# A change to a kernel

A Trainium2 kernel in raw Bass. Each change is traced through the code before it is run; then its result is given, and at the end why.

## The inputs

From the reference program:

~~~python
D_MODEL = 1024
BATCH = 1
SEQ = 256
DEPTH = 2
GRID_W = 64
CTX_LEN = 256
D_MIX = D_MODEL
HEAD_DIM = 64
ATT_W = D_MIX // 2
N_HEADS = ATT_W // HEAD_DIM
N_KV_HEADS = 2
GQA_GROUP = N_HEADS // N_KV_HEADS
KV_W = N_KV_HEADS * HEAD_DIM
CONV_W = D_MIX // 4
FOUR_W = D_MIX - ATT_W - CONV_W
FOUR_HEADS = 4
FOUR_HEAD_DIM = FOUR_W // FOUR_HEADS
CONV_K = 31
WINDOW = 128
BLOCK = 128
ROPE_BASE = 10000.0
EPS = 1e-6
NEG_INF = -1e30
SPLITS = (ATT_W, KV_W, KV_W, ATT_W, CONV_W, CONV_W, CONV_W, FOUR_W, FOUR_W)
IN_W = ATT_W + 2 * KV_W + ATT_W + 3 * CONV_W + 2 * FOUR_W
DEPTH_2 = 1
ROPE_THETA = 10000.0
RMS_EPS = 1e-6
Q_BLOCK = 128
A_HEADS = 8
A_KV_HEADS = 2
IDX_HEADS = 4
IDX_DIM = 64
TOPK_MAX = 256
B_PATTERNS = ((128, 1), (512, 4), (2048, 16))
B_N_GROUPS = 3
B_HEADS = 8
MEM_LEN = 256
M_HEADS = 4
M_HEAD_DIM = 128
BRANCH_WIDTH = 512
N_BRANCHES = 3
MOE_GROUPS = 4
EXPERTS_PER_GROUP = 4
N_EXPERTS = 16
MOE_TOPK = 2
EXPERT_HIDDEN = 512
IN_WIDTH = 6212
def setup_inputs(seed=0):
    out = dict(first_inputs(seed))
    for name, value in second_inputs(seed + 1).items():
        if name != "x":
            out[name + "_2"] = value
    return out
def setup_inputs(seed=0):
    import zlib
    import numpy as np
    out = dict(_drawn_inputs(seed))
    spreads = {}
    factors = {'attn_sink': 8.0,
     'conv_b': 3.333,
     'conv_ln_g': 4.75,
     'conv_ln_b': 3.989,
     'b_four': 4.503,
     'g_mem_2': 8.0,
     'b_gate_2': 2.725,
     'b_group_2': 29.84,
     'b_sub_2': 43.792,
     'g_final_2': 7.774,
     'g_ffn_2': 6.942}
    for name, (base, spread) in spreads.items():
        noise = np.random.default_rng([zlib.crc32(name.encode()), seed]).standard_normal(out[name].shape)
        drawn = base * np.exp(spread * noise) if base else spread * noise
        out[name] = jnp.asarray(drawn.astype(out[name].dtype))
    for name, factor in factors.items():
        out[name] = (out[name] * factor).astype(out[name].dtype)
    return out
~~~

## The kernel

This version passes the check below. Parts that the changes do not touch are left out, as marked.

~~~python
from contextlib import ExitStack
import numpy as np
import concourse.bass as bass
from concourse import mybir
ALU = mybir.AluOpType
ACT = mybir.ActivationFunctionType
AX = mybir.AxisListType
F32 = mybir.dt.float32
P = 128
D = 1024
KT = D // P
SEQ = 256
TT = SEQ // P
# ... lines 14 to 22 left out
IN1 = 20
AQ, AK, AV, IQ, IK, BQ, BK, BV, MQ = 0, 4, 5, 6, 8, 9, 21, 33, 45
IN2 = 49
MK, MV = IN2, IN2 + 4
# ... lines 27 to 32 stand in the diff
SLOTS = 6
BASE = PADDED // UNIT
PAIR_UNITS = 12
PAIRS = N_EXP // 2
# ... lines 37 to 70 left out
def constants():
    f = np.float32
    c0, c1, c2 = np.zeros((P, N_C0), f), np.zeros((P, N_C1), f), np.zeros((P, N_C2), f)
# ... lines 74 to 114 left out
def build(nc, w_stream, x_in, mem_in, cols_in, wfour_in, wsmall_in, c0_in, c1_in, c2_in, out):
    ctx = ExitStack()
    with ctx:
        def sb(name, shape):
            return ctx.enter_context(nc.sbuf_tensor(name, shape, F32))
        def sem(name):
            return ctx.enter_context(nc.semaphore(name))
        ring = sb("ring", [P, SLOTS, UNIT, KT * P])
        X = sb("X", [P, 2, KT, SEQ])
        H = sb("H", [P, 2, KT, SEQ])
        PR = sb("PR", [P, 2 * IN1, SEQ])
        UN = sb("UN", [P, 4352])
        Y = sb("Y", [P, 16, SEQ])
        RS = sb("RS", [P, 512])
        RI = sb("RI", [P, 512])
        MOD = sb("MOD", [P, DEPTH, ADA, 2])
        GS = sb("GS", [P, KT, 2])
        SC = sb("SC", [P, KT, 2])
# ... lines 133 to 136 left out
        S = sb("S", [P, 2, 772])
# ... lines 138 to 140 left out
        c0 = sb("c0", [P, N_C0])
# ... lines 142 to 177 left out
        MK1 = E1[:, 6800:6832].rearrange("p (t n) -> p t n", t=TT)
        CN = E1[:, 6832:6840]
        lin = [ctx.enter_context(nc.psum_tensor(f"lin{i}", [P, 512], F32)) for i in range(2)]
        aux = [ctx.enter_context(nc.psum_tensor(f"aux{i}", [P, 512], F32)) for i in range(2)]
# ... lines 182 to 189 stand in the diff
        bias_ready, probs_ready, sink_in = (sem(n) for n in ("bias_ready", "probs_ready", "sink_in"))
        silu_c, sinks_ready, pads_ready = sem("silu_c"), sem("sinks_ready"), sem("pads_ready")
        sq_ready, sq_used = sem("sq_ready"), sem("sq_used")
        dve_step = sem("dve_step")
        roped, conv_done, conv_sq, conv_norm, conv_act = (
            sem(n) for n in ("roped", "conv_done", "conv_sq", "conv_norm", "conv_act"))
        idx_mask, merged, gains_ready = sem("idx_mask"), sem("merged"), sem("gains_ready")
        NORMS = ["l0", "l1", "fin1", "mix", "mem", "ffn", "fin2"]
        normed = {n: sem(f"normed_{n}") for n in NORMS}
        shifted = {n: sem(f"shifted_{n}") for n in ("l0", "l1")}
        route_a, route_b, places_from = sem("route_logits"), sem("route_exp"), sem("places_from")
        rows_turned = sem("rows_turned")
        (e_first, e_third, e_silu, e_hidden, e_turned, e_hid_in, e_gathered, e_te_in, e_y, e_y_lo, e_y_hi, e_sel, e_sw,
         e_swt, e_swt_in, e_out, e_added, pairs_in) = (sem(n) for n in (
             "e_first", "e_third", "e_silu", "e_hidden", "e_turned", "e_hid_in", "e_gathered", "e_te_in", "e_y", "e_y_lo",
             "e_y_hi", "e_sel", "e_sw", "e_swt", "e_swt_in", "e_out", "e_added", "pairs_in"))
        def col(name, i=0, n=1):
            a = COL[name][0] + i
            return cols[:, a:a + n]
# ... lines 209 to 257 left out
        turn = {}
# ... lines 259 to 262 left out
        def _(pe):
            mm, tr = nc.tensor.matmul, nc.tensor.transpose
            at = {"lin": 0, "aux": 0, "block": 0, "sq": 0, "owed": 0, "open": 0}
            def lin_bank(key=None):
                n = at["lin"]
                if n >= 2:
                    pe.wait_ge(lin_taken, n - 1)
                at["lin"] += 1
                if key is not None:
                    turn[key] = n
                return lin[n % 2]
            def aux_bank(key=None):
                n = at["aux"]
                if n >= 2:
                    pe.wait_ge(aux_taken, n - 1)
# ... lines 278 to 281 left out
            def frees(m):
                if at["owed"]:
                    at["owed"] -= 1
                    m.then_inc(unit_free, 1)
            def unit_of_weights():
                u = at["block"] // UNIT
                at["block"] += UNIT
                at["owed"], at["open"] = at["owed"] + at["open"], 0
                pe.wait_ge(unit_in[u % SLOTS], 16 * (u // SLOTS + 1))
                return ring[:, u % SLOTS, :, :].rearrange("p b (k n) -> p (b k) n", n=512)
# ... lines 292 to 299 left out
            def product(dst, rhs, wait_k=None):
                w = block_of_weights()
                for k in range(KT):
                    if wait_k:
                        wait_k(k)
                    m = mm(dst, w[:, k, :], rhs(k), start=k == 0, stop=k == KT - 1)
                    if k < KT - 1:
                        frees(m)
                return m
            def mean_square(name, ns):
                bank = lin_bank(name)
                for k in range(KT):
                    pe.wait_ge(sq_ready, at["sq"] * KT + k + 1)
# ... lines 313 to 334 stand in the diff
                for j in range(3):
                    if j:
                        pe.wait_ge(rows_turned, 2 * layer + j)
                    q = slice(32 * j, 32 * j + 2)
                    for r in range(2):
                        for c in range(4):
                            t = 12 * r + 4 * j + c
                            m = tr(bank[:, 2 * t:2 * t + 2], S[q, r, 1 + c * P:1 + (c + 1) * P], t0("ident")[q, 32 * j:32 * j + 2])
                    if j < 2:
                        m.then_inc(rows_turned, 1)
                m.then_inc(lin_ready, 1)
            def rotate(key, src, n_done):
                pe.wait_ge(lin_taken, n_done + 1)
                mm(aux_bank(("rot", key))[:, 0:SEQ], cb[:, 0:P], src, start=True, stop=True).then_inc(aux_ready, 1)
            def turn_tile(key, n_done, v, n):
                pe.wait_ge(lin_taken, n_done + 1)
                bank = aux_bank(("turn", key))
                for j in range(n):
                    m = tr(bank[:, j * P:(j + 1) * P], SQ[:, v % 2, j * P:(j + 1) * P], t0("ident"))
                m.then_inc(aux_ready, 1)
            def attention(name):
                items = STAGES[name]
                for i in range(len(items) + 2):
# ... lines 358 to 367 left out
                    if 1 <= i <= len(items):
# ... lines 369 to 371 left out
                        for j in range(nk):
# ... lines 373 to 375 left out
                            if j % 4 == 3 or j == nk - 1:
                                m.then_inc(lin_ready, 1)
                        T_LAST[g] = at["lin"] - 1
                    if i >= 2:
                        it, g = items[i - 2], first[name] + i - 2
                        pe.wait_ge(lin_taken, T_LAST[g] + 1)
# ... lines 382 to 384 left out
                        for j, v in enumerate(it["vs"]):
                            m = mm(bank[:, 0:v.shape[-1]], PT[:, g % 2, j * P:(j + 1) * P], v, start=j == 0, stop=j == nk - 1)
                        m.then_inc(aux_ready, 1)
            def outputs_turned(name, key, base, ns):
                pe.wait_ge(aux_taken, V_TURN[first[name] + len(STAGES[name]) - 1] + 1)
                for j in range(4):
                    bank = aux_bank((key, j))
# ... lines 392 to 401 stand in the diff
                if layer:
                    mean_square(L, 2)
                later, v = None, 0
                for t in range(IN1):
                    both = layer == 0 or t in (KK, VV)
                    n = 512 if both else 256
                    bank = lin_bank((L, t))
                    product(bank[:, 0:n], (lambda k: H[:, 0:2, k, :]) if both else (lambda k: H[:, 0, k, :]),
                            (lambda k: pe.wait_ge(shifted[L], 2 * k + 2)) if t == 0 else None).then_inc(lin_ready, 1)
                    if later:
                        later()
                        later = None
                    if t == KK or QQ <= t < FU:
                        later = lambda t=t: rotate((L, t), P1[:, t, 0, :], turn[L, t])
# ... lines 416 to 421 stand in the diff
                for t in range(2):
                    m = mm(bank[:, 0:n], t0("ones_c"), CV[:, t, 0:ns, :], start=t == 0, stop=t == 1)
                m.then_inc(aux_ready, 1)
                pe.wait_ge(aux_taken, turn["turn", (L, FU + 1)] + 1)
                for s in range(ns):
                    for f in range(2):
                        bank = aux_bank((L, "dft", s, f))
                        for t in range(TT):
                            m = mm(bank[:, :], FT[:, s * TT + t, f * P:(f + 1) * P], t1(f"dft{t}"), start=t == 0, stop=t == 1)
# ... lines 431 to 433 left out
                for t in range(2):
                    m = mm(bank[:, 0:n], t0("ones_c"), SQ[:, t, 0:n], start=t == 0, stop=t == 1)
                m.then_inc(lin_ready, 1)
                for f in range(2):
                    pe.wait_ge(aux_taken, turn[L, "dft", ns - 1, f] + 1)
                    bank = aux_bank((L, "mix", f))
                    mm(bank[:, 0:n], t1("bc"), CS[:, f, 0:ns, 0:256], start=True, stop=False)
                    mm(bank[:, 0:n], t1("bs"), CS[:, f, 0:ns, 256:512], start=False, stop=True).then_inc(aux_ready, 1)
                pe.wait_ge(aux_taken, turn[L, "mix", 1] + 1)
                for t in range(2):
                    bank = aux_bank((L, "four", t))
# ... lines 445 to 452 stand in the diff
                pe.wait_ge(aux_taken, turn[(L, "o"), 3] + 1)
# ... lines 454 to 472 stand in the diff
                    later = lambda t=t: rotate(("in2", t), PR[:, AT[t], :], turn["in2", t])
                    ropes += 1
                if t == BQ:
                    bank = aux_bank("iw")
                    for tt in range(TT):
                        for k in range(KT):
                            m = mm(bank[:, 4 * tt:4 * tt + 4], H[:, 0, k, tt * P:(tt + 1) * P], wsmall[:, k, 20:24],
                                   start=k == 0, stop=k == KT - 1)
                    m.then_inc(aux_ready, 1)
                if t == BQ + 2:
                    pe.wait_ge(roped, 5 * DEPTH + 8)
                    for tt in range(TT):
                        s, w = IDX_TURN + tt, P * (tt + 1)
                        pe.wait_ge(scores_taken, s - 1)
                        for h in range(4):
                            r = slice(h % 2 * HD, h % 2 * HD + HD)
                            a = h % 2 * 512 + h // 2 * w
# ... lines 490 to 508 stand in the diff
            attention("b")
            outputs_turned("b", "ob", 2, 1)
            attention("m")
            outputs_turned("m", "om", 0, 1)
            for mp in range(4):
                for t in (2 * mp, 2 * mp + 1):
                    for b in range(3):
                        bank = lin_bank(("gate", t, b))
                        product(bank[:, 0:SEQ], lambda k: H[:, 0, k, :]).then_inc(lin_ready, 1)
                if mp == 0:
                    pe.wait_ge(aux_taken, turn["om", 3] + 1)
# ... lines 520 to 534 left out
            for tt in range(TT):
                for k in range(KT):
                    pe.wait_ge(normed["ffn"], k + 1)
# ... lines 538 to 540 left out
            for tt in range(TT):
                for half in range(2):
# ... lines 543 to 545 left out
                    m.then_inc(lin_ready, 1)
# ... lines 547 to 553 left out
            mm(bank[:, 32:48], one, MK1[:, 1, :], start=False, stop=True).then_inc(aux_ready, 1)
# ... lines 555 to 562 left out
            def scatter(i):
                pe.wait_ge(e_y_lo, i + 1)
                pe.wait_ge(e_y_hi, i + 1)
                pe.wait_ge(e_swt_in, i + 1)
                for q in range(4):
                    if q >= 2:
                        pe.wait_ge(e_added, 4 * i + q - 1)
                    for b in range(2):
                        a = 2 * q + b
                        m = mm(sc[:, 1, q % 2 * 512 + b * SEQ:q % 2 * 512 + (b + 1) * SEQ], YS[:, a * P:(a + 1) * P], SWT,
                               start=True, stop=True)
                    m.then_inc(e_out, 1)
            pe.wait_ge(aux_taken, at["aux"])
            pe.wait_ge(lin_taken, at["lin"])
# ... lines 577 to 582 left out
            with pe.Fori(0, n_pairs) as i:
# ... lines 584 to 587 left out
                def both(bank, left, n_k, j0, done):
                    for half in range(n_k // 4):
                        w = [unit(j0 + 2 * half + x) for x in range(2)]
                        for k in range(4):
                            for x in range(2):
                                c = slice(x * CAP, (x + 1) * CAP)
                                last = 4 * half + k == n_k - 1
                                m = mm(bank[c, :], left[:, 4 * half + k, c], w[x][:, k, :], start=half + k == 0, stop=last)
                                if not (last and x == 1):
                                    frees(m)
                        at["owed"] += 2
                    m.then_inc(done, 1)
# ... lines 600 to 607 stand in the diff
                for k in range(4):
                    m = tr(aux[0][:, k * P:(k + 1) * P], HS[:, k * P:(k + 1) * P], t0("ident"))
                m.then_inc(e_turned, 1)
                pe.wait_ge(e_hid_in, i + 1)
# ... lines 612 to 625 left out
            for k in range(KT):
                pe.wait_ge(sq_ready, at["sq"] * KT + k + 1)
                m = mm(bank[:, 0:SEQ], t0("ones_d"), SQ[:, k % 2, 0:SEQ], start=k == 0, stop=k == KT - 1)
                m.then_inc(lin_ready if k == KT - 1 else sq_used, 1)
        @block.sync
        def _(sp):
            def load(u, slot):
                src = w_stream[u] if isinstance(u, int) else w_stream[bass.ds(u, 1)].rearrange("u p b n -> (u p) b n")
                sp.dma_start(ring[:, slot, :, :], src).then_inc(unit_in[slot], 16)
# ... lines 635 to 651 left out
            sp.wait_ge(normed["fin2"], KT)
            sp.dma_start(out, H[:, 0, :, :]).then_inc(out_s, 16)
            sp.wait_ge(out_s, 16)
        @block.scalar
        def _(act):
            fn = nc.scalar.activation
            at = {"lin": 0, "sq": 0}
            def take():
                n = at["lin"]
# ... lines 661 to 675 stand in the diff
                sinks = sum(x["sink"] is not None for n_, its in STAGES.items() for x in its if first[n_] < first[name])
                for i in range(len(items) + 1):
                    if i < len(items):
                        it, g = items[i], first[name] + i
# ... lines 680 to 685 left out
                        p = S[:, g % 2, lo:1 + it["w"]]
                        fn(p, p, ACT.Exp, bias=ST[:, g % 4, 1:2], scale=it["scale"],
                           accum_out=ST[:, g % 4, 2:3]).then_inc(probs_ready, 1)
                    if i >= 1:
                        it, g = items[i - 1], first[name] + i - 1
                        if g >= 2:
                            act.wait_ge(aux_ready, V_TURN[g - 2] + 1)
                        for a in range(0, it["w"], 512):
                            b = min(a + 512, it["w"])
# ... lines 695 to 727 stand in the diff
                    bank = take()[:, 0:n * SEQ]
                    if t == VV or FU <= t < GA:
                        if v >= 2:
                            act.wait_ge(aux_ready, turn["turn", (L, FU + v - 3 if v > 2 else VV)] + 1)
                        fn(SQ[:, v % 2, 0:n * SEQ], bank, ACT.Copy).then_inc(lin_taken, 1)
                        v += 1
# ... lines 734 to 756 stand in the diff
                        act.wait_ge(aux_ready, turn["turn", ("in2", turned[v - 2])] + 1)
                    fn(SQ[:, v % 2, 0:SEQ], bank, ACT.Copy).then_inc(lin_taken, 1)
                    v += 1
                else:
                    fn(PR[:, AT[t], :], bank, ACT.Copy).then_inc(lin_taken, 1)
            for name in "abm":
                attention(name)
            for t in range(KT):
                for b in range(3):
                    fn(PR[:, 3 * t + b, :], take()[:, 0:SEQ], ACT.Sigmoid, bias=col("b_gate", b * KT + t)).then_inc(lin_taken, 1)
            squares("ffn", lambda k: X[:, 0, k, :], 1, lambda k: act.wait_ge(aux_taken, turn["out2", k] + 1))
            for tt in range(TT):
                for half in range(2):
                    fn(TK[:, tt, 512 * half:512 * half + 512], take()[:, :], ACT.Copy).then_inc(lin_taken, 1)
            act.wait_ge(route_a, 1)
            for tt in range(TT):
                r = RO[:, tt, :]
                fn(r[:, 44:48], r[:, 0:4], ACT.Exp, bias=r[:, 24:25], accum_out=r[:, 25:26])
                fn(r[:, 26:27], r[:, 27:28], ACT.Exp, bias=r[:, 28:29]).then_inc(route_b, 1)
            act.wait_ge(pairs_in, 1)
            n_pairs = act.value_load(NP[0:1, 0:1], min_val=PAIRS, max_val=PAIRS * PASSES)
            def gathered(n):
                for half in range(2):
                    act.wait_ge(e_gathered, 2 * n + half + 1)
                    fn(TE[:, 4 * half:4 * half + 4, :].rearrange("p k n -> p (k n)"), sc[:, 0, half * 512:(half + 1) * 512],
                       ACT.Copy).then_inc(e_te_in, 1)
            gathered(0)
            with act.Fori(0, n_pairs) as i:
                act.wait_ge(e_first, i + 1)
                fn(SG, lin[0][:, :], ACT.Silu).then_inc(e_silu, 1)
                gathered(i + 1)
                act.wait_ge(e_turned, i + 1)
                fn(HT.rearrange("p k n -> p (k n)"), aux[0][:, :], ACT.Copy).then_inc(e_hid_in, 1)
                act.wait_ge(e_y, 2 * i + 1)
                fn(YS[:, 0:512], aux[1][:, :], ACT.Copy).then_inc(e_y_lo, 1)
            act.wait_ge(e_added, 4 * n_pairs + 4)
            for k in range(KT):
                if k >= 2:
                    act.wait_ge(sq_used, (KT - 1) * at["sq"] + k - 1)
                fn(SQ[:, k % 2, 0:SEQ], X[:, 0, k, :], ACT.Square).then_inc(sq_ready, 1)
            act.wait_ge(lin_ready, at["lin"] + 1)
            fn(RS[:, 0:SEQ], lin[0][:, 0:SEQ], ACT.Sqrt, bias=col("eps")).then_inc(lin_taken, 1)
        @block.gpsimd
        def _(pool):
# ... lines 801 to 804 left out
            for name in ("l0", "l1"):
                for i, it in enumerate(STAGES[name]):
# ... lines 807 to 809 left out
                    nc.gpsimd.tensor_copy(S[:, g % 2, 0:1], SK[:, it["sink"]:it["sink"] + 1]).then_inc(sink_in, 1)
        @block.vector
        def _(dve):
            v = nc.vector
            at = {"aux": 0, "step": 0}
            def step(ins):
                at["step"] += 1
                ins.then_inc(dve_step, 1)
                return at["step"]
            def after(n):
                dve.wait_ge(dve_step, n)
            def take(key=None):
                n = at["aux"]
                assert key is None or turn[key] == n, (key, turn[key], n)
                at["aux"] += 1
                dve.wait_ge(aux_ready, n + 1)
                return aux[n % 2]
            def norm(name, src, dst, gain, ns):
                n = ns * SEQ
                dve.wait_ge(lin_taken, turn[name] + 1)
                after(step(v.reciprocal(RI[:, 0:n], RS[:, 0:n])))
                for k in range(KT):
                    for s in range(ns):
                        v.scalar_tensor_tensor(out=dst(k, s), in0=src(k, s), scalar=gain(k, s), in1=RI[:, s * SEQ:(s + 1) * SEQ],
                                               op0=ALU.mult, op1=ALU.mult).then_inc(normed[name], 1)
                dve.wait_ge(normed[name], ns * KT)
            def modulation(layer):
                dve.wait_ge(lin_taken, turn["mod", layer] + 1)
                for s in range(2):
                    n = step(v.tensor_tensor(MOD[:, layer, :, s], MOD[:, layer, :, s], col(f"b_ada{layer}", 0, ADA), ALU.add))
                return n
# ... lines 841 to 855 left out
            def attention(name):
                items = STAGES[name]
                for i in range(len(items) + 2):
                    if i < len(items):
# ... lines 860 to 868 left out
                        v.tensor_scalar(st[:, 1:2], st[:, 0:1], -it["scale"], None, ALU.mult).then_inc(bias_ready, 1)
                    if i >= 2:
# ... lines 871 to 875 left out
                        v.tensor_scalar(it["o"], bank[:, 0:it["o"].shape[-1]], st[:, 3:4], None, ALU.mult).then_inc(aux_taken, 1)
            dve.wait_ge(cols_in_s, 16)
            v.tensor_scalar(SK[:, :], col("sink", 0, 16), float(HD) ** 0.5, None, ALU.mult).then_inc(sinks_ready, 1)
            n_mod = modulation(0)
            for layer in range(DEPTH):
                L = f"l{layer}"
# ... lines 882 to 884 left out
                if layer == 0:
                    dve.wait_ge(x_in_s, 16)
                norm(L, lambda k, s: X[:, s, k, :], lambda k, s: H[:, s, k, :], lambda k, s: GS[:, k, s:s + 1], 2)
                dve.wait_ge(lin_taken, turn[L, CA + 1] + 1)
# ... lines 889 to 893 left out
                def conv(n_taps):
                    for _ in range(min(n_taps, len(taps))):
# ... lines 896 to 900 left out
                        else:
                            ins = v.scalar_tensor_tensor(out=CV[:, t, 0:ns, :], in0=u, scalar=w, in1=CV[:, t, 0:ns, :],
# ... lines 903 to 907 left out
                for t in [KK, VV, QQ, QQ + 1, QQ + 2, QQ + 3, FU, FU + 1]:
                    conv(7)
                    if t == VV:
                        bank = take(("turn", (L, t)))
                        v.tensor_copy(VT.rearrange("p t n -> p (t n)"), bank[:, :]).then_inc(aux_taken, 1)
                    elif t >= FU:
                        bank = take(("turn", (L, t)))
                        v.tensor_copy(FT[:, 0:2 * ns, (t - FU) * P:(t - FU + 1) * P],
                                      bank[:, 0:n].rearrange("p (j n) -> p j n", n=P)).then_inc(aux_taken, 1)
                    else:
                        dve.wait_ge(lin_taken, turn[L, t] + 1)
# ... lines 919 to 921 left out
                for t in range(2):
                    ins = v.tensor_tensor(CV[:, t, 0:ns, :], CV[:, t, 0:ns, :], bank[:, 0:n].rearrange("p (s n) -> p s n", s=ns), ALU.subtract)
                ins.then_inc(aux_taken, 1)
                dve.wait_ge(aux_taken, at["aux"])
                for t in range(2):
                    ins = v.tensor_tensor(SQ[:, t, 0:n].rearrange("p (s n) -> p s n", s=ns), CV[:, t, 0:ns, :], CV[:, t, 0:ns, :], ALU.mult)
                ins.then_inc(conv_sq, 1)
                for s in range(ns):
                    for f in range(2):
                        v.tensor_copy(CS[:, f, s, :], take((L, "dft", s, f))[:, :]).then_inc(aux_taken, 1)
                dve.wait_ge(lin_taken, turn[L, "var"] + 1)
                after(step(v.reciprocal(RI[:, 0:n], RS[:, 0:n])))
                for t in range(2):
                    ins = v.tensor_tensor(CV[:, t, 0:ns, :], CV[:, t, 0:ns, :], RI[:, 0:n].rearrange("p (s n) -> p s n", s=ns), ALU.mult)
                ins.then_inc(conv_norm, 1)
                for f in range(2):
                    v.tensor_copy(FF[:, f, 0:ns, :], take((L, "mix", f))[:, 0:n].rearrange("p (s n) -> p s n", s=ns)).then_inc(aux_taken, 1)
                dve.wait_ge(lin_taken, turn[L, GF + 1] + 1)
                for t in range(2):
                    bank = take((L, "four", t))
                    v.scalar_tensor_tensor(out=YB[:, 6 + t, 0:ns, :], in0=bank[:, 0:n].rearrange("p (s n) -> p s n", s=ns),
                                           scalar=col(f"b_four{layer}", t), in1=P1[:, GF + t, 0:ns, :],
                                           op0=ALU.add, op1=ALU.mult).then_inc(aux_taken, 1)
                for t in range(2):
                    dve.wait_ge(conv_act, 2 * layer + t + 1)
                    v.tensor_tensor(YB[:, 4 + t, 0:ns, :], CV[:, t, 0:ns, :], P1[:, GC + t, 0:ns, :], ALU.mult)
                if layer == 0:
                    n_mod = modulation(1)
                attention(L)
                for j in range(4):
# ... lines 952 to 957 stand in the diff
                        ins = v.scalar_tensor_tensor(out=X[:, s, t, :], in0=bank[:, s * SEQ:(s + 1) * SEQ],
# ... lines 959 to 973 stand in the diff
                elif BV <= t < MQ:
                    v.tensor_copy(BVT[:, :, (t - BV) * P:(t - BV + 1) * P],
                                  take(("turn", key))[:, 0:SEQ].rearrange("p (t n) -> p t n", t=TT)).then_inc(aux_taken, 1)
                elif t >= MV:
# ... lines 978 to 983 stand in the diff
                    v.tensor_copy(IW[:, :, 0:4], take("iw")[:, 0:8].rearrange("p (t n) -> p t n", t=TT)).then_inc(aux_taken, 1)
                    dve.wait_ge(aux_taken, at["aux"])
                if t == BQ + 1:
# ... lines 987 to 1007 left out
                if t == BQ + 1 + TOPK // 8:
                    for tt in range(TT):
                        w = P * (tt + 1)
                        after(step(v.tensor_scalar(MA[:, tt, 0:w], DS[:, tt, 0:w], GONE, NEG, ALU.not_equal, ALU.mult)))
                        ins = v.tensor_tensor(MA[:, tt, 0:w], MA[:, tt, 0:w], t2(f"causal{tt}"), ALU.add)
# ... lines 1013 to 1016 left out
            for b, name in enumerate("abm"):
                attention(name)
                for j in range(4):
                    v.tensor_copy(Y[:, 4 * b + j, :], take(("o" + name, j))[:, 0:SEQ]).then_inc(aux_taken, 1)
            for mp in range(4):
                for b in range(3):
                    for t in (2 * mp, 2 * mp + 1):
                        dve.wait_ge(lin_taken, turn["gate", t, b] + 1)
                        g = PR[:, 3 * t + b, :]
                        v.tensor_tensor(g, take(("branch", t, b))[:, 0:SEQ], g, ALU.mult).then_inc(aux_taken, 1)
                dve.wait_ge(aux_taken, at["aux"])
# ... lines 1028 to 1030 left out
                for t in (2 * mp, 2 * mp + 1):
                    v.tensor_tensor(H[:, 1, t, :], PR[:, 3 * t, :], PR[:, 3 * t + 2, :], ALU.add).then_inc(merged, 1)
            for t in range(KT):
                v.tensor_tensor(X[:, 0, t, :], take(("out2", t))[:, 0:SEQ], X[:, 0, t, :], ALU.add).then_inc(aux_taken, 1)
            dve.wait_ge(aux_taken, at["aux"])
            plain("ffn", X[:, 0], H[:, 0], "g_ffn")
            bank = take("route")
            for tt in range(TT):
                r = RO[:, tt, :]
                ins = v.tensor_tensor(r[:, 0:20], bank[:, 20 * tt:20 * tt + 20], col("b_route", 0, 20), ALU.add)
                if tt == 0:
                    step(ins)
            ins.then_inc(aux_taken, 1)
            dve.wait_ge(aux_taken, at["aux"])
# ... lines 1045 to 1098 left out
            v.memset(RO[:, 0, 94:95], 0.0).then_inc(aux_taken, 1)
            n_pairs = dve.value_load(NP[0:1, 0:1], min_val=PAIRS, max_val=PAIRS * PASSES)
            def slots(dst, n, weight, done):
                for tt in range(TT):
                    for x in range(2):
                        w = CX[:, tt, bass.ds(2 * n + x, 1)] if weight else None
                        ins = v.tensor_scalar(dst[:, tt, x * CAP:(x + 1) * CAP], t0("iota"), PX[:, tt, bass.ds(2 * n + x, 1)], w,
                                              ALU.is_equal, *([ALU.mult] if weight else []))
                ins.then_inc(done, 1)
            def add_outputs(n):
                for q in range(4):
                    dve.wait_ge(e_out, 4 * n + q + 1)
                    x = X[:, 0, 2 * q:2 * q + 2, :].rearrange("p k n -> p (k n)")
                    v.tensor_tensor(x, sc[:, 1, q % 2 * 512:q % 2 * 512 + 512], x, ALU.add).then_inc(e_added, 1)
            slots(SEL, 0, False, e_sel)
            with dve.Fori(0, n_pairs) as i:
# ... lines 1115 to 1124 stand in the diff
                v.tensor_copy(SWT, sc[:, 1, 512:512 + SEQ]).then_inc(e_swt_in, 1)
                dve.wait_ge(e_added, 4 * i + 4)
            add_outputs(n_pairs)
            dve.wait_ge(e_added, 4 * n_pairs + 4)
            plain("fin2", X[:, 0], H[:, 0], "g_final")
def tiles_of(w, n):
    return w.reshape(KT, P, n, P).transpose(2, 1, 0, 3).reshape(n, P, KT * P)
def rows_of(w):
    return w.reshape(4, P, 512).transpose(1, 0, 2).reshape(P, 4 * 512)
def ada_of(w):
    return np.stack([rows_of(w[h * 512:(h + 1) * 512, (3 * r + j) * 512:(3 * r + j + 1) * 512])
                     for r in range(2) for h in range(2) for j in range(3)])
# ... lines 1137 to 1141 left out
def kernel(**inputs):
# ... lines 1143 to 1148 left out
    in1 = np.concatenate([cbb, ca, k, v, q[grouped], fu, ga, gc, gf])
    o = np.cumsum([0, 512, 128, 128, 256, 64, 4, 1536, 1536, 1536, 512])
    aq, ak, av, iq, ik, iw, bq, bk, bv, mq = (np.arange(o[i], o[i + 1]) for i in range(10))
    in2 = np.concatenate([aq[grouped], ak, av, iq, ik, ik, bq, bk, bv, mq])
# ... lines 1153 to 1161 stand in the diff
        stream += [gates[b * KT + t][None] for t in (2 * mp, 2 * mp + 1) for b in range(3)]
        stream += [branches[b][mp][None] for b in range(3)]
    stream.append(tiles_of(a["w_out_2"][0], KT))
    stream.append(np.zeros((PADDED - N_HEAD_BLOCKS, P, KT * P), np.float32))
# ... lines 1166 to 1191 left out
    x_in = np.stack([a["x"][0], a["ctx"][0]]).transpose(2, 0, 1).reshape(KT, P, 2, SEQ).transpose(1, 2, 0, 3)
    mem_in = a["mem_2"][0].T.reshape(KT, P, SEQ).transpose(1, 0, 2)
# ... lines 1194 to 1196 left out
    c0, c1, c2 = constants()
# ... lines 1198 to 1208 left out
~~~

## The check

Each version is built for the chip and then run in the instruction-level simulator with its race detector on. The run must end, and the outputs must be finite and agree with the reference within bounds. A version can fail by a data race, a semaphore race, a deadlock, NaN or inf, wrong values, a read of memory that it has not written, or a refusal by the build. The simulator fills memory that was never written with NaN and refuses most reads of bytes that still belong to an earlier tile.

## Change 1, to the kernel above

~~~diff
--- before.py
+++ after.py
@@ -27,6 +27,7 @@
 AT = {AQ + i: i for i in range(5)} | {IQ + i: 5 + i for i in range(3)} | {BQ + i: 8 + i for i in range(24)} \
     | {MQ + i: 32 + i for i in range(4)} | {MK + i: 36 + i for i in range(4)}
 ADA = 24
+ADA_1 = (7, 13)
 N_HEAD_BLOCKS = DEPTH * (ADA + IN1 + KT) + IN2 + 8 + ADA + 12 + KT
 PADDED = N_HEAD_BLOCKS + N_HEAD_BLOCKS % 2
 UNIT = 2
@@ -182,8 +183,8 @@
         sc = ctx.enter_context(nc.psum_tensor("sc", [P, 2, 1024], F32))
         unit_in = [sem(f"unit_in{i}") for i in range(SLOTS)]
         unit_free = sem("unit_free")
-        cols_in_s, x_in_s, consts_in, mem_in_s, c2_in_s, out_s = (
-            sem(n) for n in ("cols_in", "x_in", "consts_in", "mem_in", "c2_in", "out_stored"))
+        cols_in_s, c0_in_s, x_in_s, consts_in, mem_in_s, c2_in_s, out_s = (
+            sem(n) for n in ("cols_in", "c0_in", "x_in", "consts_in", "mem_in", "c2_in", "out_stored"))
         lin_ready, lin_taken = sem("lin_ready"), sem("lin_taken")
         aux_ready, aux_taken = sem("aux_ready"), sem("aux_taken")
         scores_ready, scores_taken = sem("scores_ready"), sem("scores_taken")
@@ -313,22 +314,21 @@
                     m = mm(bank[:, 0:ns * SEQ], t0("ones_d"), SQ[:, k % 2, 0:ns * SEQ], start=k == 0, stop=k == KT - 1)
                     m.then_inc(lin_ready if k == KT - 1 else sq_used, 1)
                 at["sq"] += 1
-            def modulation(layer):
-                for r in range(2):
-                    bank = lin_bank(("ada", layer, r))
-                    for half in range(2):
-                        w = [unit_of_weights() for _ in range(3)]
-                        for k in range(4):
-                            for j in range(3):
-                                m = mm(bank[32 * j:32 * j + 2, :], SC[:, 4 * half + k, :], w[j][:, k, :],
-                                       start=half == 0 and k == 0, stop=half == 1 and k == 3)
-                                if half == 0 or k < 3 or j < 2:
-                                    frees(m)
-                        if half == 0:
-                            at["owed"] += 3
-                    m.then_inc(lin_ready, 1)
-                    at["owed"] += 3
-                bank = None
+            def ada_rows(layer, r):
+                bank = lin_bank(("ada", layer, r))
+                for half in range(2):
+                    w = [unit_of_weights() for _ in range(3)]
+                    for k in range(4):
+                        for j in range(3):
+                            m = mm(bank[32 * j:32 * j + 2, :], SC[:, 4 * half + k, :], w[j][:, k, :],
+                                   start=half == 0 and k == 0, stop=half == 1 and k == 3)
+                            if half == 0 or k < 3 or j < 2:
+                                frees(m)
+                    if half == 0:
+                        at["owed"] += 3
+                m.then_inc(lin_ready, 1)
+                at["owed"] += 3
+            def ada_turned(layer):
                 for r in range(2):
                     pe.wait_ge(lin_taken, turn["ada", layer, r] + 1)
                 bank = lin_bank(("mod", layer))
@@ -392,10 +392,13 @@
                     for t in range(ns * TT):
                         m = tr(bank[:, t * P:(t + 1) * P], O[:, base + t, j * P:(j + 1) * P], t0("ident"))
                     m.then_inc(aux_ready, 1)
-            pe.wait_ge(consts_in, 4 * 16)
+            pe.wait_ge(silu_c, 1)
+            ada_rows(0, 0)
+            pe.wait_ge(c0_in_s, 16)
             mean_square("l0", 2)
-            pe.wait_ge(silu_c, 1)
-            modulation(0)
+            ada_rows(0, 1)
+            ada_turned(0)
+            pe.wait_ge(consts_in, 3 * 16)
             for layer in range(DEPTH):
                 L = f"l{layer}"
                 ns = 2 if layer == 0 else 1
@@ -416,6 +419,10 @@
                     elif t == VV or FU <= t < GA:
                         later = lambda t=t, v=v: turn_tile((L, t), turn[L, t], v, 4 if t == VV else ns * TT)
                         v += 1
+                    if layer == 0 and t in ADA_1:
+                        ada_rows(1, ADA_1.index(t))
+                    if layer == 0 and t == IN1 - 1:
+                        ada_turned(1)
                 n = ns * SEQ
                 pe.wait_ge(conv_done, layer + 1)
                 bank = aux_bank((L, "mean"))
@@ -445,8 +452,8 @@
                     for f in range(2):
                         m = mm(bank[:, 0:n], wfour[:, layer, f, t * P:(t + 1) * P], FF[:, f, 0:ns, :], start=f == 0, stop=f == 1)
                     m.then_inc(aux_ready, 1)
-                if layer == 0:
-                    modulation(1)
+                if layer == 1:
+                    mean_square("mem", 1)
                 pe.wait_ge(roped, 5 * (layer + 1))
                 attention(L)
                 outputs_turned(L, (L, "o"), 0, ns)
@@ -454,19 +461,30 @@
                 for t in range(KT):
                     bank = aux_bank((L, "out", t))
                     product(bank[:, 0:n], lambda k: YB[:, k, 0:ns, :]).then_inc(aux_ready, 1)
+            def memory(t):
+                bank = lin_bank(("in2", t))
+                product(bank[:, 0:SEQ], lambda k: H[:, 1, k, :],
+                        (lambda k: pe.wait_ge(normed["mem"], k + 1)) if t == MK else None).then_inc(lin_ready, 1)
+            memory(MK)
+            memory(MK + 1)
             mean_square("fin1", 1)
+            memory(MK + 2)
+            memory(MK + 3)
             mean_square("mix", 1)
-            mean_square("mem", 1)
-            pe.wait_ge(c2_in_s, 16)
             later, v, ropes = None, 0, 5 * DEPTH
-            for t in range(IN2):
-                bank = lin_bank(("in2", t))
-                product(bank[:, 0:SEQ], lambda k: H[:, 0, k, :],
-                        (lambda k: pe.wait_ge(normed["mix"], k + 1)) if t == 0 else None).then_inc(lin_ready, 1)
+            for t in [MV, MV + 1, MV + 2, MV + 3] + list(range(IN2)):
+                if t >= MV:
+                    memory(t)
+                else:
+                    bank = lin_bank(("in2", t))
+                    product(bank[:, 0:SEQ], lambda k: H[:, 0, k, :],
+                            (lambda k: pe.wait_ge(normed["mix"], k + 1)) if t == 0 else None).then_inc(lin_ready, 1)
                 if later:
                     later()
                     later = None
-                if t == AV or BV <= t < MQ:
+                if t == 0:
+                    pe.wait_ge(c2_in_s, 16)
+                if t == AV or BV <= t < MQ or t >= MV:
                     later = lambda t=t, v=v: turn_tile(("in2", t), turn["in2", t], v, TT)
                     v += 1
                 elif t < MQ:
@@ -490,19 +508,8 @@
                             m = mm(sc[:, s % 2, a:a + w], PR[r, AT[IQ] + h // 2, tt * P:(tt + 1) * P],
                                    PR[r, AT[IK], 0:w], start=True, stop=True, skip_group_check=True)
                         m.then_inc(scores_ready, 1)
-            for t in range(MK, MK + 8):
-                bank = lin_bank(("in2", t))
-                product(bank[:, 0:SEQ], lambda k: H[:, 1, k, :],
-                        (lambda k: pe.wait_ge(normed["mem"], k + 1)) if t == MK else None).then_inc(lin_ready, 1)
-                if later:
-                    later()
-                    later = None
-                if t >= MV:
-                    later = lambda t=t, v=v: turn_tile(("in2", t), turn["in2", t], v, TT)
-                    v += 1
-            later()
             pe.wait_ge(roped, ropes)
-            pe.wait_ge(aux_taken, turn["turn", ("in2", MV + 3)] + 1)
+            pe.wait_ge(aux_taken, turn["turn", ("in2", MQ - 1)] + 1)
             pe.wait_ge(idx_mask, 1)
             attention("a")
             outputs_turned("a", "oa", 0, 1)
@@ -600,8 +607,8 @@
                 for half in range(2):
                     pe.wait_ge(e_te_in, 2 * i + half + 1)
                 both(lin[0], TE, KT, 0, e_first)
+                scatter(i)
                 both(lin[1], TE, KT, 4, e_third)
-                scatter(i)
                 pe.wait_ge(e_sel, i + 2)
                 gather()
                 pe.wait_ge(e_hidden, i + 1)
@@ -661,15 +668,15 @@
                 at["lin"] += 1
                 act.wait_ge(lin_ready, n + 1)
                 return lin[n % 2]
-            def squares(name, src, ns, ready):
+            def squares(name, src, ns, ready, between=None):
                 for k in range(KT):
                     ready(k)
+                    if k == 2 and between:
+                        between()
                     if k >= 2:
                         act.wait_ge(sq_used, (KT - 1) * at["sq"] + k - 1)
                     fn(SQ[:, k % 2, 0:ns * SEQ], src(k), ACT.Square).then_inc(sq_ready, 1)
                 at["sq"] += 1
-                if name == "mem":
-                    act.wait_ge(normed["mix"], 1)
                 fn(RS[:, 0:ns * SEQ], take()[:, 0:ns * SEQ], ACT.Sqrt, bias=col("eps")).then_inc(lin_taken, 1)
             def attention(name):
                 items = STAGES[name]
@@ -695,33 +702,37 @@
                             fn(PT[:, g % 2, a:b], take()[:, 0:b - a], ACT.Copy).then_inc(lin_taken, 1)
             act.dma_start(cols[:, :], cols_in).then_inc(cols_in_s, 16)
             act.dma_start(X[:, :, :, :], x_in).then_inc(x_in_s, 16)
-            act.dma_start(c0[:, :], c0_in).then_inc(consts_in, 16)
+            act.dma_start(c0[:, :], c0_in).then_inc(c0_in_s, 16)
             act.dma_start(cb[:, :], c1_in).then_inc(consts_in, 16)
             act.dma_start(wfour[:, :, :, :], wfour_in).then_inc(consts_in, 16)
             act.dma_start(wsmall[:, :, :], wsmall_in).then_inc(consts_in, 16)
             act.wait_ge(cols_in_s, 16)
             fn(SC.rearrange("p k s -> p (k s)"), col("c", 0, 16), ACT.Silu).then_inc(silu_c, 1)
-            def modulation(layer):
-                for r in range(2):
-                    bank = take()
-                    for j in range(3):
-                        q = slice(32 * j, 32 * j + 2)
-                        m = fn(S[q, r, 1:513], bank[q, :], ACT.Copy)
-                    m.then_inc(lin_taken, 1)
+            def ada_rows(r):
+                bank = take()
+                for j in range(3):
+                    q = slice(32 * j, 32 * j + 2)
+                    m = fn(S[q, r, 1:513], bank[q, :], ACT.Copy)
+                m.then_inc(lin_taken, 1)
+            def ada_turned(layer):
                 fn(MOD[:, layer, :, :].rearrange("p t s -> p (t s)"), take()[:, 0:2 * ADA], ACT.Copy).then_inc(lin_taken, 1)
             for layer in range(DEPTH):
                 L = f"l{layer}"
                 ns = 2 if layer == 0 else 1
                 last = (lambda k: None) if layer == 0 else (lambda k: act.wait_ge(aux_taken, turn["l0", "out", k] + 1))
                 if layer == 0:
+                    ada_rows(0)
                     act.wait_ge(x_in_s, 16)
                 squares(L, lambda k: X[:, 0:2, k, :], 2, last)
                 if layer == 0:
-                    modulation(0)
+                    ada_rows(1)
+                    ada_turned(0)
                 for k in range(KT):
                     for s in range(2):
                         act.wait_ge(normed[L], 2 * k + s + 1)
                         fn(H[:, s, k, :], H[:, s, k, :], ACT.Identity, bias=MOD[:, layer, k, s:s + 1]).then_inc(shifted[L], 1)
+                if layer == 1:
+                    act.dma_start(X[:, 1, :, :], mem_in).then_inc(mem_in_s, 16)
                 v = 0
                 for t in range(IN1):
                     n = 2 if layer == 0 or t in (KK, VV) else 1
@@ -734,23 +745,30 @@
                     else:
                         f = ACT.Sigmoid if t < CA else ACT.Silu if t >= GA else ACT.Copy
                         fn(P1[:, t, 0:n, :], bank, f).then_inc(lin_taken, 1)
+                    if layer == 0 and t in ADA_1:
+                        ada_rows(ADA_1.index(t))
+                    if layer == 0 and t == IN1 - 1:
+                        ada_turned(1)
                 n = ns * SEQ
                 fn(RS[:, 0:n], take()[:, 0:n], ACT.Sqrt, bias=col("eps")).then_inc(lin_taken, 1)
                 act.wait_ge(conv_norm, layer + 1)
                 for t in range(2):
                     v_ = CV[:, t, 0:ns, :]
                     fn(v_, v_, ACT.Silu, bias=col(f"ln_b{layer}", t), scale=col(f"ln_g{layer}", t)).then_inc(conv_act, 1)
-                if layer == 0:
-                    modulation(1)
+                if layer == 1:
+                    squares("mem", lambda k: X[:, 1, k, :], 1, lambda k: act.wait_ge(mem_in_s, 16))
                 attention(L)
-            squares("fin1", lambda k: X[:, 0, k, :], 1, lambda k: act.wait_ge(aux_taken, turn["l1", "out", k] + 1))
+            def memory_keys(j):
+                for t in (MK + j, MK + j + 1):
+                    fn(PR[:, AT[t], :], take()[:, 0:SEQ], ACT.Copy).then_inc(lin_taken, 1)
+            squares("fin1", lambda k: X[:, 0, k, :], 1, lambda k: act.wait_ge(aux_taken, turn["l1", "out", k] + 1),
+                    lambda: memory_keys(0))
             act.dma_start(cb[:, 0:N_C2], c2_in).then_inc(c2_in_s, 16)
-            act.dma_start(X[:, 1, :, :], mem_in).then_inc(mem_in_s, 16)
-            squares("mix", lambda k: X[:, 0, k, :], 1, lambda k: act.wait_ge(normed["fin1"], k + 1))
-            squares("mem", lambda k: X[:, 1, k, :], 1, lambda k: act.wait_ge(mem_in_s, 16))
+            squares("mix", lambda k: X[:, 0, k, :], 1, lambda k: act.wait_ge(normed["fin1"], k + 1),
+                    lambda: memory_keys(2))
             v = 0
-            turned = [AV] + list(range(BV, MQ)) + list(range(MV, MV + 4))
-            for t in range(MV + 4):
+            turned = list(range(MV, MV + 4)) + [AV] + list(range(BV, MQ))
+            for t in list(range(MV, MV + 4)) + list(range(IN2)):
                 bank = take()[:, 0:SEQ]
                 if t in turned:
                     if v >= 2:
@@ -952,6 +970,9 @@
                     bank = take(((L, "o"), j))
                     v.tensor_tensor(YB[:, j, 0:ns, :], bank[:, 0:n].rearrange("p (s n) -> p s n", s=ns), P1[:, GA + j, 0:ns, :],
                                     ALU.mult).then_inc(aux_taken, 1)
+                if layer == 1:
+                    dve.wait_ge(lin_taken, turn["mem"] + 1)
+                    after(step(v.reciprocal(RI[:, 0:SEQ], RS[:, 0:SEQ])))
                 for t in range(KT):
                     bank = take((L, "out", t))
                     for s in range(ns):
@@ -959,15 +980,16 @@
                                                      scalar=MOD[:, layer, 2 * KT + t, s:s + 1], in1=X[:, s, t, :],
                                                      op0=ALU.mult, op1=ALU.add)
                     ins.then_inc(aux_taken, 1)
+                    if layer == 1:
+                        v.scalar_tensor_tensor(out=H[:, 1, t, :], in0=X[:, 1, t, :], scalar=col("g_mem", t), in1=RI[:, 0:SEQ],
+                                               op0=ALU.mult, op1=ALU.mult).then_inc(normed["mem"], 1)
             def plain(name, src, dst, gain):
                 norm(name, lambda k, s: src[:, k, :], lambda k, s: dst[:, k, :], lambda k, s: col(gain, k), 1)
             dve.wait_ge(aux_taken, at["aux"])
+            dve.wait_ge(normed["mem"], KT)
             plain("fin1", X[:, 0], X[:, 0], "final_g")
-            dve.wait_ge(normed["fin1"], KT)
             plain("mix", X[:, 0], H[:, 0], "g_mix")
-            plain("mem", X[:, 1], H[:, 1], "g_mem")
-            dve.wait_ge(c2_in_s, 16)
-            for t in range(MV + 4):
+            for t in list(range(MV, MV + 4)) + list(range(IN2)):
                 key = ("in2", t)
                 if t == AV:
                     v.tensor_copy(AVT[:, :, :], take(("turn", key))[:, 0:SEQ].rearrange("p (t n) -> p t n", t=TT)).then_inc(aux_taken, 1)
@@ -978,6 +1000,8 @@
                     v.tensor_copy(MVT[:, :, (t - MV) * P:(t - MV + 1) * P],
                                   take(("turn", key))[:, 0:SEQ].rearrange("p (t n) -> p t n", t=TT)).then_inc(aux_taken, 1)
                 elif t < MQ:
+                    if t == 0:
+                        dve.wait_ge(c2_in_s, 16)
                     dve.wait_ge(lin_taken, turn[key] + 1)
                     rope(key, PR[:, AT[t], :], t2("cos"), t2("sin"))
                 if t == BQ - 1:
@@ -1115,10 +1139,10 @@
                 dve.wait_ge(e_gathered, 2 * i + 2)
                 slots(SEL, i + 1, False, e_sel)
                 slots(SW, i, True, e_sw)
+                add_outputs(i)
                 dve.wait_ge(e_silu, i + 1)
                 dve.wait_ge(e_third, i + 1)
                 v.tensor_tensor(HS, lin[1][:, :], SG, ALU.mult).then_inc(e_hidden, 1)
-                add_outputs(i)
                 dve.wait_ge(e_y, 2 * i + 2)
                 v.tensor_copy(YS[:, 512:1024], aux[0][:, :]).then_inc(e_y_hi, 1)
                 dve.wait_ge(e_swt, i + 1)
@@ -1153,9 +1177,12 @@
     def units(*blocks):
         b = np.concatenate(blocks)
         return b.reshape(len(b) // UNIT, UNIT, P, KT * P).transpose(0, 2, 1, 3).reshape(-1, P, UNIT * KT * P)
-    head = [ada_of(a["w_ada"][0]), units(tiles_of(a["w_in"][0][:, in1], IN1)), ada_of(a["w_ada"][1])]
+    ada_1, w_in_0 = ada_of(a["w_ada"][1]), tiles_of(a["w_in"][0][:, in1], IN1)
+    cuts = [t + 1 for t in ADA_1]
+    head = [ada_of(a["w_ada"][0]), units(w_in_0[:cuts[0]]), ada_1[:6], units(w_in_0[cuts[0]:cuts[1]]), ada_1[6:],
+            units(w_in_0[cuts[1]:])]
     stream = [tiles_of(a["w_out"][0], KT), tiles_of(a["w_in"][1][:, in1], IN1), tiles_of(a["w_out"][1], KT),
-              tiles_of(a["w_in_2"][0][:, in2], IN2), tiles_of(a["w_mem_kv_2"][0], 8)]
+              tiles_of(a["w_mem_kv_2"][0], 8), tiles_of(a["w_in_2"][0][:, in2], IN2)]
     gates = tiles_of(a["w_gate_2"][0], ADA)
     branches = [pairs_of(a["w_branch_2"][0, b]) for b in range(3)]
     for mp in range(4):
~~~

### Trace

1. The diff, in order.
   - `ADA_1 = (7, 13)`.
   - `c0_in_s` is split from `consts_in`, which now totals 48.
   - PE `modulation` becomes `ada_rows` and `ada_turned`; layer 0's rows straddle `mean_square("l0")`, and layer 1's sit inside layer 0's projection loop.
   - `mean_square("mem")` moves before layer 1's attention.
   - Memory products go around `fin1` and `mix`, with MV tiles ahead of the in2 tiles; the c2 wait goes to t == 0.
   - `scatter(i)` moves before the third product.
   - ACT mirrors all of this (`between`, `memory_keys`, an earlier `mem_in` DMA, a reordered `turned`).
   - DVE does the memory norm inside layer 1's output loop and `add_outputs(i)` earlier.
   - The host stream is reordered.

2. Start-up. `pe.wait_ge(silu_c, 1)` guards SC, and `ada_rows` needs only SC and the ring. c0 (`ones_d`, `ident`) is first read in `mean_square`, after `c0_in_s` 16. cb, wfour and wsmall are read after `consts_in` 48, which is three increments of 16, the full total, so no partial count can pass. DVE reads of c1 tables follow ACT copies of products that PE issued behind that wait. Any waits on `consts_in` in left-out lines cannot be judged.

3. Do PE and ACT agree on lin turns at the start? PE: ada r0 = 0, l0 = 1, ada r1 = 2 (waits `lin_taken` 1), mod = 3 (waits for 0 and 2 taken, then bank wait 2). ACT: `ada_rows(0)` takes 0, squares take 1, `ada_rows(1)` takes 2, `ada_turned` takes 3. They match.

4. Can the six-slot ring starve? Units 0-2 are used by half 0 and owed; units 3-5 fill the other slots. In half 1 the first three matmuls free 0-2, so `ada_rows(0, 1)` can wait for units 6-8 while 3-5 are owed. Those are freed in its half 0, before units 9-11. After a product, at most one unit is open beside three needed: four slots. No starvation.

5. Stream order. `ADA_1` 7 and 13 cut after 8 and 14 blocks, both even, so units stay whole. `ada_of` iterates r, then h, then j, so `ada_1[:6]` is r = 0. PE consumes 8 blocks, six units, 6 blocks, six units, 6 blocks. Then the outputs, layer 1, its outputs, eight memory blocks (MK..MV+3) and 49 in2 blocks match `stream`.

6. Layer 1's ada inside layer 0. After (L,7) PE takes the next lin turn for ada, then (L,8); ACT does `take` for t = 7, then `ada_rows(0)`. The rotation for t = 7 runs later on an aux bank, keyed by its own turn. After t = 19 both sides do `ada_turned`, then var. S: layer 0's transposes ended before ACT took "mod", so ACT's new writes are safe. Attention writes S only after DVE's `modulation(1)` wait on `turn["mod", 1]`. Does the Pool write at column 0 collide? The rows occupy columns 1 to 512, so no.

7. Memory load. X[:, 1] is overwritten by a DMA issued after ACT waited for `normed[L]` up to 16, which follows every DVE read; ACT's own square reads precede the sqrt which that norm waited for. Layer 1 has ns = 1, so its outputs write only X[:, 0].

8. Memory squares. The sq order is l0, l1, mem, fin1, mix, ffn, fin2 on both engines. SQ was last read by the var product, and ACT took var's `lin_ready`. RS was last read by DVE's var reciprocal; ACT waits for `conv_norm`, later on DVE, before writing RS again. DVE reads RS after `lin_taken` of `turn["mem"]`, and ACT's next RS write (fin1) lies behind `aux_taken` of "out" tiles that DVE issues after that reciprocal. The guard removed from `squares` had protected the old order only.

9. Is there a cycle before layer 1's attention? PE's mean_square needs ACT's squares; ACT needs `conv_norm`; DVE gives that after var, which PE issued earlier. DVE then waits for `conv_act`, which ACT issues before the squares. No cycle.

10. H[:, 1] is written by DVE in the output loop. Among its earlier readers are PE's KK and VV products, complete because TensorE matmuls complete in program order, as the Trainium skill's TensorE page states, and DVE has since taken later PE results. RI is protected: `after(step(...))` before use, and `normed["mem"]` 8 before fin1 rewrites it.

11. The lin interleave at the end of layer 1, with MK as turn n: MK n, MK+1 n+1, fin1 n+2, MK+2 n+3, MK+3 n+4, mix n+5. PE's fin1 bank waits for n taken; ACT writes squares 0 and 1, then `memory_keys(0)` takes n and n+1 before waiting on `sq_used`. MK needs `normed["mem"]`, which DVE issues without needing ACT there. Then ACT takes fin1, squares 0 and 1 of mix, `memory_keys(2)`, and mix. The orders agree and nothing waits in a ring.

12. `memory_keys` writes PR 36-39, which held gates. DVE's gate reads precede the output tiles ACT has waited for, so the write is ordered.

13. In2 loop. PE, ACT and DVE all use MV..MV+3, then 0..48. Turn tiles for MV use `ident` from c0, so no c2 is needed; PE waits c2 at t == 0 before the first rotation (issued at t = 1) and DVE before its first rope. ACT's `turned` list begins with the MV tiles, matching v. PE's last `later` is from t = 44 and runs at t = 45, so the dropped trailing `later()` loses nothing. MVT is now written before the index work: might it share bytes with DS? AVT 256 + BVT 3072 + MVT 1024 = 4352, UN's width exactly. The views' definitions are left out, but this supports disjointness. MQ copies are covered by the `lin_taken` waits of attention "a".

14. Expert loop. For i = 0, PE does first, scatter(0), third; scatter's q = 2 needs `e_added` 1. DVE, after `e_gathered` 2 and the slots, runs `add_outputs(0)` before waiting for `e_third`, so it supplies that increment. In the old DVE order this would be a cycle (hidden waits for third, third behind scatter), but both sides moved. For a middle i, `e_y_lo`, `e_y_hi` and `e_swt_in` at i + 1 come from the previous trip. SWT and YS are rewritten only after later PE signals. `e_hidden` now implies that the additions are done, a stronger order for reuse of sc[:, 1]. Ring frees keep their sequence, since scatter frees none.

15. Weighing: no fault follows from the printed lines. The riskiest new access is the early RS/RI memory norm in layer 1; it closes with `act.wait_ge(conv_norm, layer + 1)` on one side and fin1's `aux_taken` wait on the other. What remains is left-out lines (any other `consts_in` waits, the aliasing views). The forecast is a pass.

Verdict before the run: it passes the check (chance of passing: 88 in 100).

### Result

The version passed the check.

## Why change 1 passed

A near version deadlocked:

~~~text
DeadlockException: Deadlock detected!
simulate(): machine quiescent with 15 timeline(s) still parked — deadlock:
  Core 0: PE waits for DVE, DVE waits for PE.
  The program has branches, so an instruction said to be still to come may never run.
  Core 0: PE is stuck at I-3531 (Matmult, kernel.py:579): e_added (Sem166) is 0 and must be >= 1. DVE I-7243 (TensorTensor, kernel.py:1136) would add 1, but comes 2 instructions after I-7237, where DVE is stuck; 7 more instructions would add to it.
[cut]
~~~

From that version to this one:

~~~diff
--- before.py
+++ after.py
@@ -1140,8 +1140,8 @@
                 slots(SEL, i + 1, False, e_sel)
                 slots(SW, i, True, e_sw)
+                add_outputs(i)
                 dve.wait_ge(e_silu, i + 1)
                 dve.wait_ge(e_third, i + 1)
                 v.tensor_tensor(HS, lin[1][:, :], SG, ALU.mult).then_inc(e_hidden, 1)
-                add_outputs(i)
                 dve.wait_ge(e_y, 2 * i + 2)
                 v.tensor_copy(YS[:, 512:1024], aux[0][:, :]).then_inc(e_y_hi, 1)
~~~

The place that could most easily have broken is the expert loop. PE's order became `both(lin[0], ...)`, `scatter(i)`, `both(lin[1], TE, KT, 4, e_third)`. `scatter` stops at q = 2 on `pe.wait_ge(e_added, 4 * i + q - 1)`, which on trip 0 needs 1. Only DVE's `add_outputs` raises `e_added`.

The line that keeps this right is `add_outputs(i)` placed ahead of `dve.wait_ge(e_third, i + 1)`. DVE then drains the first two quarters as `e_out` arrives, PE finishes the scatter, and the third product follows.

The near version left `add_outputs(i)` after the HS product. PE stood in `scatter(0)` with `e_added` 0 and 1 required, so `e_third` was never raised. The message says DVE's adding TensorTensor comes 2 instructions after I-7237, where DVE is stuck. That is likely the wait on `e_third`, since PE had issued the first product and ACT's Silu needs only `e_first`; the cut message does not name it. Four adds in the loop and four after it make the one named plus the 7 more.

The rule comes from the code and the message, and agrees with the skill overview: each engine runs its own stream and meets others only through semaphores. In the kernel before the change the third product preceded the scatter, so the late `add_outputs(i)` was safe there.

On a chip. No chip run of this version is shown, and a pass in the simulator leaves that open.

The trace in hindsight. Step 14 decided it: it named the exact cycle, "hidden waits for third, third behind scatter", and the move that removes it. Recounted: `4 * i + q - 1` is 1 at i = 0, q = 2, and the message asks for the same 1.



Left-out lines carry parts of steps 2, 6, 12, 13 and 14: any other waits on `consts_in`, the attention writes to S, the `P1` view, the UN views, and what raises `e_y_lo`, `e_y_hi` and `e_swt_in` to 1 before trip 0. The near run reached the `e_added` wait, so those three were met there. The passing run settles the other doubts for the simulator only.

To carry over. When one engine's block with a mid-block wait is moved ahead of a signal, check that the engine answering that wait does so before it waits for the signal. Here `scatter` before `e_third` required `add_outputs` before the `e_third` wait.
